# A change to a kernel

A Trainium2 kernel in raw Bass. Each change is traced through the code before it is run; then its result is given, and at the end why.

## The inputs

From the reference program:

~~~python
D_MODEL = 1024
BATCH = 1
SEQ = 512
DEPTH = 1
HEAD_DIM = 64
RWKV_HEADS = 8
RWKV_DIM = RWKV_HEADS * HEAD_DIM
LORA_W = 64
LORA_A = 64
LORA_G = 128
RWKV_COLS = 3 * RWKV_DIM + LORA_W + LORA_A + LORA_G
ATTN_PATTERNS = ((128, 1), (512, 4), (2048, 16))
ATTN_HEADS_PER_GROUP = 4
ATTN_HEADS = ATTN_HEADS_PER_GROUP * len(ATTN_PATTERNS)
ATTN_DIM = ATTN_HEADS * HEAD_DIM
ATTN_COLS = 3 * ATTN_DIM
ATTN_OUT_DIM = ATTN_HEADS_PER_GROUP * HEAD_DIM
ROT_DIM = HEAD_DIM // 4
ROPE_THETA = 500000.0
N_BRANCH = 2
IN_COLS = RWKV_COLS + ATTN_COLS + N_BRANCH * D_MODEL
MOE_GROUPS = 4
EXPERTS_PER_GROUP = 8
N_EXPERTS = MOE_GROUPS * EXPERTS_PER_GROUP
TOP_K_INNER = 2
D_EXPERT = D_MODEL // 2
MOE_BLOCK = 128
NORM_EPS = 1e-6
GN_EPS = 64e-5
DEPTH_2 = 2
CHUNK = 64
N_HEADS_A = 8
N_IDX_HEADS = 8
D_IDX = 64
TOPK_MAX = 256
Q_BLOCK = 128
N_HEADS_B = 8
N_PAST_CHUNKS = 8
BAND = (N_PAST_CHUNKS + 1) * CHUNK
REL_LO = -(CHUNK - 1)
REL_HI = 256
N_REL = REL_HI - REL_LO + 1
EPS = 1e-6
def setup_inputs(seed=0):
    out = dict(first_inputs(seed))
    for name, value in second_inputs(seed + 1).items():
        if name != "x":
            out[name + "_2"] = value
    return out
def setup_inputs(seed=0):
    import zlib
    import numpy as np
    out = dict(_drawn_inputs(seed))
    spreads = {}
    factors = {'gn_w': 2.832,
     'q_norm_g': 8.0,
     'k_norm_g': 8.0,
     'b_merge': 4.344,
     'b_router_group': 4.395,
     'b_router_expert': 3.527,
     'g_mix_2': 8.0,
     'b_in_2': 7.071,
     'qn_a_2': 8.0,
     'kn_a_2': 8.0,
     'qn_b_2': 8.0,
     'kn_b_2': 8.0,
     'rel_bias_2': 8.0,
     'g_ffn_2': 6.74}
    for name, (base, spread) in spreads.items():
        noise = np.random.default_rng([zlib.crc32(name.encode()), seed]).standard_normal(out[name].shape)
        drawn = base * np.exp(spread * noise) if base else spread * noise
        out[name] = jnp.asarray(drawn.astype(out[name].dtype))
    for name, factor in factors.items():
        out[name] = (out[name] * factor).astype(out[name].dtype)
    return out
~~~

## The kernel

This version passes the check below. Parts that the changes do not touch are left out, as marked.

~~~python
import itertools
from contextlib import ExitStack
import numpy as np
import concourse.bass as bass
from concourse import mybir
F32 = mybir.dt.float32
I32 = mybir.dt.int32
F32R = mybir.dt.float32r
BF16 = mybir.dt.bfloat16
ALU = mybir.AluOpType
ACT = mybir.ActivationFunctionType
AX = mybir.AxisListType.X
M, AD, SU, MX = ALU.mult, ALU.add, ALU.subtract, ALU.max
# ... lines 14 to 76 left out
    def up(self, name, *label, by=1):
        self.counts[name] = self.counts.get(name, 0) + by
        if label:
            self.also(name, *label)
        return self.handle(name), by
# ... lines 82 to 86 left out
    def at(self, *label):
        if not self.known:
            return None, 0
        name, value = self.known[label]
        return self.handle(name), value
    def now(self, name):
        return self.handle(name), self.counts.get(name, 0)
# ... lines 94 to 104 left out
class Engine:
    def __init__(self, e):
        self.e, self.seen = e, {}
    def wait_ge(self, sem, value):
        if value > 0 and self.seen.get(id(sem), 0) < value:
            self.seen[id(sem)] = value
            self.e.wait_ge(sem, value)
    def branch(self, flag):
        return self.e.If(self.e.value_load(flag, min_val=0, max_val=1024) > 0)
    def matmul(self, *a, **k):
        return self.e.matmul(*a, **k)
    def transpose(self, *a, **k):
        return self.e.transpose(*a, **k)
    def activation(self, *a, **k):
        return self.e.activation(*a, **k)
    def tensor_tensor(self, *a, **k):
        return self.e.tensor_tensor(*a, **k)
    def tensor_scalar(self, *a, **k):
        return self.e.tensor_scalar(*a, **k)
    def scalar_tensor_tensor(self, *a, **k):
        return self.e.scalar_tensor_tensor(*a, **k)
# ... lines 126 to 131 left out
    def tensor_copy(self, *a, **k):
        return self.e.tensor_copy(*a, **k)
# ... lines 134 to 157 left out
HP = [slice(0, 64), slice(64, 128)]
NW, NH = 4, 3
BASE = 16512
AT_CON, AT_COLB, AT_SMALL, AT_X, AT_H, AT_RING, AT_HALF, AT_FREE, TOP = (0, 1808, 2096, 2816, 6912, 15104, 19200, 25344,
                                                                       53200)
SIDE_BANKS = (4, 5, 6, 7)
GEMM_BANKS = (0, 1, 2, 3)
def program(nc, T, out):
    ctx = ExitStack()
    marks = Marks(nc, ctx)
    up, landed, also, at, now = marks.up, marks.landed, marks.also, marks.at, marks.now
    psum = ctx.enter_context(nc.psum_tensor("psum", [128, 8, 512], F32))
    def bank(i):
        return psum[:, i, :]
# ... lines 172 to 222 left out
    def tile_view(buf, n):
        w, nk, _ = tiles[n]
# ... lines 225 to 242 left out
    for L in range(2):
# ... lines 244 to 251 left out
        G_gate2.append(chunks_of(w2, [((3784, 2760)[n] + half * 512 + q * 256, 256) for half in range(2)
# ... lines 253 to 255 left out
        part = []
        for k0, chs in zip((0, 12), FF):
            ups = [(c0, w, [chunks_of(wgu, [(u * 2816 + c0, w)])[0] for u in range(2)]) for c0, w in chs]
            nk = sum(w for _, w in chs) // 128
            part.append((ups, nk, chunks_of(wdn[k0 * 128:(k0 + nk) * 128, :], HALVES)))
        G_ffn.append(part)
# ... lines 262 to 268 left out
    rk = Area(AT_FREE)
    US = rk("US", 14, 512)
    yH = [sb(f"yH{p}", AT_FREE + (8 + p) * 512, 512, dt=F32R) for p in range(4)]
    yL = [sb(f"yL{p}", AT_FREE + (4 + p) * 512, 512, dt=F32R) for p in range(4)]
    gup, Vn1, gnw, gnb = rk("gup", 512), rk("Vn1", 512), rk("gnw", 4, 64), rk("gnb", 4, 64)
    zr = Area(AT_RING + 3 * 1024, AT_HALF)
    Vn = [zr("Vn0", 512), Vn1]
    z_rope, z_ss, z_g = zr("z_rope", 3, 2 * 8 * 8), zr("z_ss", 4, 8), {who: zr(f"z_g{who}", 16) for who in ("q", "k")}
    Zst = sb("Zst", AT_HALF + 4096, 4, 512)
    bon, mean, var = rk("bon", 8), rk("mean", 8), rk("var", 8)
    AT_LATE = rk.lo
    lora, omka, om = rk("lora", 2, 512), rk("omka", 4), rk("om", 14)
# ... lines 281 to 318 stand in the diff
    v_rows = nc.dram_tensor("v_rows", [512, 768], F32).ap()
    qk_rows = nc.dram_tensor("qk_rows", [2, 6, 128, 512], F32).ap()
    gate_rows = nc.dram_tensor("gate_rows", [4, 4, 128, 512], F32).ap()
    qT, kT = sb("qT", AT_HALF + 2048, 6, 512), sb("kT", AT_H + 5120, 6, 512)
    toe = sb("toe", AT_H, 640)
    Vrow, Vmid, Vres = sb("Vrow", AT_H + 1024, 4, 256), sb("Vmid", AT_H + 2048, 3, 256), sb("Vres", AT_H + 3072, 4, 512)
# ... lines 325 to 340 left out
    e1, o1, o2, t32, inv = ex("e1", 4, 32), ex("o1", 4, 32), ex("o2", 4, 32), ex("t32", 4, 32), ex("inv", 4, 4)
# ... lines 342 to 394 left out
    MODULATION = [(m_in0, m_acc0, m_turn0, 512), (m_in1, m_acc1, m_turn1, 1024)]
    n4_xn, n4_ht = sb("n4_xn", AT_FREE, 4, 1024), sb("n4_ht", AT_FREE + 4096, 2, 512)
    TURN_BANKS, OUT_BANKS, GATE_BANKS = (4, 5), (6, 7), (2, 3)
    class Attention:
# ... lines 399 to 420 left out
        def end(self, u):
# ... lines 422 to 441 left out
    def attention1_order():
# ... lines 443 to 457 left out
        for t in range(20):
# ... lines 459 to 470 left out
            for step, *which in special.get(t, []):
                if step in ("joint", "permute", "spread"):
                    banks[step, *which] = turn_bank(),
                yield step, *which, *banks.get((step.removesuffix("_out"), *which), ())
    jobs = []
    for kind in ("b", "a"):
        for hp in range(4):
            for tb in range(4):
# ... lines 479 to 488 left out
                jobs.append(dict(pieces=[piece_], c=tb * 128, out=o, first=tb == 0, end=tb == 3, tb=tb, hp=hp,
                                 key=(kind, hp), acc=hp % 2))
    A2 = []
    for L in range(2):
        b2s = Area(at_scratch)
        A2.append(Attention(f"a2{L}", jobs, b2s, b2s, 512, 4, 3, 2, ((0, 1), (0, 1))))
    stage2 = [b2s(f"stage2{i}", 512) for i in range(2)]
    SLOT_PARTS = ((0, 2), (2, 16))
# ... lines 497 to 503 stand in the diff
        for n, (tag, ci, ch) in enumerate(WOVEN):
            for ti in range(len(ch.tiles)):
                for j in range(4):
                    yield [("gemm", n, ti, j)] + ([("spill", *full)] if full else [])
                    full = (n, j) if ti == len(ch.tiles) - 1 else None
# ... lines 509 to 514 left out
    EARLY = ("cum", "cl", "gain", "key", "kds", "Kt", "ka", "Bb", "Aa")
    def early_steps(pr):
# ... lines 517 to 520 left out
        for x in EARLY:
            for d in range(2):
                yield "early", pr, d, x
    def front_order():
        early = lambda *xs: [("early", 0, d, x) for x in xs for d in range(2)]
        after = {(0, 0): [],
                 (0, 1): [("U", 0), ("shift", 12), ("shift", 13)],
                 (1, 0): [("x",)],
                 (1, 1): [("tables",), ("lora", 0, 0, 0)],
                 (1, 2): [("lora", 0, 0, 1), ("early", 0, 0, "cum")],
                 (1, 3): [("U", 1), ("lora", 0, 1, 0), ("shift", 4), ("kk", 0, "squares")],
                 (2, 0): [("lora", 0, 1, 1), ("early", 0, 1, "cum"), ("kk", 0, "sums"), ("shift", 5)],
                 (2, 1): [("kk", 0, "root")] + early("cl") + [("shift", 6)],
                 (2, 2): [("kk", 0, "inverse")] + early("gain", "key") + [("shift", 7)],
# ... lines 535 to 541 stand in the diff
            for ti in range(len(ch.tiles)):
                yield "rkv", ci, ti
                yield from after[ci, ti]
    def recurrence_order():
        woven, events, sums = woven_steps(), [], []
        def more():
# ... lines 548 to 552 left out
            for x in next(woven, []):
                yield x
                if x[0] == "spill" and WOVEN[x[1]][0] in "qk":
                    assert not events
                    sums.append(x[1:])
        def event(bank_free):
            if events and (bank_free or events[0][0] != "turn"):
                yield events.pop(0)
        yield from front_order()
        for n in range(8):
            yield from more()
            if n == 3:
                yield "values", 0
        for pr in range(4):
            i0 = 5 if pr else 8
            if pr:
                yield "begin", pr
# ... lines 570 to 586 stand in the diff
                    yield from x
            else:
                for _ in range(2):
# ... lines 590 to 602 stand in the diff
                yield from event(False)
            for x in early:
                yield x
        assert not events and not sums
    BETWEEN = {**{1 + i: ("norming", 3, i) for i in range(9)}, 11: ("gated", 3), 12: ("gated_out", 3), 13: ("turned", 3),
               14: ("turned_out", 3)}
# ... lines 609 to 611 left out
    HEADS = {"qi": (Zq, 8, 1), "ki": (ks[:, :, 128:192], 1, 0), "ka": (ks[:, :, 0:64], 1, 0), "qa": (vb, 8, 2),
# ... lines 613 to 668 left out
    def tensor_program(pe):
        free = {b: [] for b in range(8)}
        def clear(b):
            for label in free[b]:
                pe.wait_ge(*at(*label))
# ... lines 674 to 678 left out
        def gemm_tile(tag, ci, ch, ti, banks, stay, pair, ready=None):
            _, k0, nk = ch.tiles[ti]
# ... lines 681 to 685 left out
        def gemm_rows(tag, ci, ch, ti, banks, pair, ready):
            n, k0, nk = ch.tiles[ti]
            H, L = tile_view(halfH[half_of[n]], n), tile_view(halfL[half_of[n]], n)
# ... lines 689 to 708 left out
        def gemm_bank(tag, ci, ch, ti, j, banks, stay, pair, ready=None):
            n, k0, nk = ch.tiles[ti]
            H, L = tile_view(halfH[half_of[n]], n), tile_view(halfL[half_of[n]], n)
# ... lines 712 to 792 left out
        def each(o, left, right):
            for c in range(8):
                cc = slice(c * 64, c * 64 + 64)
                for h in HP:
                    i = pe.matmul(o[h, cc], left[h, cc], right[h, cc], start=True, stop=True)
            return i
        def turned(o, x):
            for c in range(8):
                cc = slice(c * 64, c * 64 + 64)
                for h in HP:
                    i = pe.matmul(o[h, cc], x[h, cc], ist[h, :], start=True, stop=True)
            return i
        def rkv_tile(ci, ti):
            run(gemm_tile("rkv", ci, G_rkv[ci], ti, GEMM_BANKS, "weights", x_of, lambda k: ("n1", "L", k)))
        def rw_kk(pr, x):
            if x == "sums":
                pe.wait_ge(*at("masks"))
                pe.wait_ge(*at("kk2", pr))
                clear(Y_BANK)
                for t in range(4):
                    i = pe.matmul(bank(Y_BANK)[:, 2 * t:2 * t + 2], SL[0]["t1"][:, t * 128:(t + 1) * 128],
                                  K("blk")[:, 0:128:64], start=True, stop=True)
                i.then_inc(*up("rw_pe", "kk_sum", pr))
                free[Y_BANK] = [("kk_sqrt", pr)]
            if x == "spread":
                clear(Y_BANK)
                pe.wait_ge(*at("kk_inverse", pr))
                for t in range(4):
                    for h in range(2):
                        i = pe.matmul(bank(Y_BANK)[HP[h], t * 128:(t + 1) * 128],
                                      kk_n[:, t, h:h + 1].to_broadcast([128, 64]), ident, start=True, stop=True)
                i.then_inc(*up("rw_pe", "kk_spread", pr))
                free[Y_BANK] = [("kk_normed", pr)]
        def rw_lora(pr, d, n):
            b, h, name = ADA_BANK, HP[n], ("lw", "a")[n]
# ... lines 828 to 830 left out
            pe.matmul(bank(b), lora[h, d, pr * 128:(pr + 1) * 128], US[h, 12, :], start=True,
                      stop=True).then_inc(*up(f"rw_pe{d}", "pe", pr, d, name))
            free[b] = [("ev", pr, d, name)]
        def rw_values(pr):
            b = ADA_BANK
            clear(b)
            pe.wait_ge(*at("us", 8 + pr))
            turned(bank(b), US[:, 8 + pr, :]).then_inc(*up("rw_pe", "v_turned", pr))
# ... lines 839 to 856 stand in the diff
                clear(b)
# ... lines 858 to 871 stand in the diff
            b = CHAIN_BANKS[0][1]
            clear(b)
            pe.wait_ge(*at("rk2", pr))
            for c in range(8):
                for h in HP:
                    i = pe.matmul(bank(b)[h, c:c + 1], SL[0]["t1"][h, c * 64:c * 64 + 64], col("rk", pr)[h, :],
                                  start=True, stop=True)
            i.then_inc(*up("rw_pe", "bonus", pr))
            free[b] = [("bon", pr)]
# ... lines 881 to 918 stand in the diff
                i.then_inc(*up("rw_pe", "Y_done", pr))
                free[Y_BANK] = [("Y", pr)]
        def rw_gemm(n, ti, j):
            tag, ci, ch = WOVEN[n]
            gemm_bank(tag, ci, ch, ti, j, GEMM_BANKS, "weights" if tag == "g" else "tokens", x_of)
        def a1_turn(who, ci, j):
            turn(("a1", who, ci), Zst, j, Y_BANK, ("a1", who, ci, "rope"), [("a1", who, ci, "o", j)])
        def rw_gated(pr):
            b = CHAIN_BANKS[0][1]
            clear(b)
            for c in range(8):
                for h in range(2):
                    i = pe.matmul(bank(b)[HP[h], c * 64:c * 64 + 64], US[:, 13, c * 64:c * 64 + 64],
                                  gup[:, (2 * pr + h) * 64:(2 * pr + h) * 64 + 64], start=True, stop=True)
            i.then_inc(*up("rw_pe", "gate", pr))
            free[b] = [("Y_gated", pr)]
        def rw_turned(pr):
            b = CHAIN_BANKS[1][1]
            clear(b)
            pe.wait_ge(*at("Y_gated", pr))
            turned(bank(b), US[:, pr, :]).then_inc(*up("rw_pe", "y_turned", pr))
# ... lines 940 to 1171 left out
        def expert_up(j):
            u = j % 2
            pe.wait_ge(*at("XT", j, 1))
            for n in range(2):
# ... lines 1176 to 1178 left out
                for k in range(8):
                    for h in range(2):
                        W = wslot[(6 * j + 2 * n + h) % 8].rearrange("p (k n) -> p k n", k=8)
# ... lines 1182 to 1190 left out
        def expert_down(j):
# ... lines 1192 to 1209 left out
            for n in range(2):
                for k in range(4):
                    for h in range(2):
                        W = wslot[(6 * j + 4 + h) % 8].rearrange("p (k n) -> p k n", k=4)
# ... lines 1214 to 1260 left out
        def projection(L):
            tag, n_side = f"p{L}", 0
            ready = {"ki": "twice", "ka": "twice", "qi": "rope", "qa": "rope", "qb": "scale", "kb": "scale"}
            for step, *args in projection_order(L):
# ... lines 1265 to 1270 left out
                if step == "turn":
# ... lines 1272 to 1274 left out
                    Z = Zk if who in ("ki", "ka") else HEADS[who][0]
                    turn((tag, who), Z, j, b, (tag, who, ready[who]), [(tag, who, "o", j)])
                if step == "score":
                    tb, hp = args
                    bs, w = [SIDE_BANKS[(n_side + h) % 4] for h in range(2)], (tb + 1) * 128
# ... lines 1280 to 1356 left out
    def scalar_program(ac):
# ... lines 1358 to 1415 left out
        def raw_norm(tag, xn, ht, shift, spare, first, second, first_tile, last):
# ... lines 1417 to 1432 left out
            for k in range(8):
                ac.wait_ge(*at(tag, "ht", k))
                ac.activation(hH[:, k, :], ht[:, k % 2, :], IDENT, bias=shift(k)).then_inc(*up("norm_act", tag, "H", k))
# ... lines 1436 to 1441 left out
        def rw_kk(pr, x):
            if x == "root":
                ac.wait_ge(*at("kk_sum", pr))
                ac.activation(kk_n.rearrange("p t h -> p (t h)"), bank(Y_BANK)[:, 0:8], SQRT).then_inc(*up("rw_act", "kk_sqrt", pr))
        def rw_lora(pr, d, n):
            name = ("lw", "a")[n]
            ac.wait_ge(*at("pe", pr, d, name))
            ac.activation(SL[d][name], bank(ADA_BANK), SIG,
                          bias=col(("wd0", "ag0")[n], 4 * d + pr)).then_inc(*up(f"rw_act{d}", "ev", pr, d, name))
        def rw_values(pr):
# ... lines 1452 to 1456 left out
            ac.activation(Vn[pr % 2], bank(ADA_BANK), COPY).then_inc(*up("rw_act", "Vn", pr))
        def rw_early(pr, d, x):
            A, s = f"rw_act{d}", SL[d]
            if x == "cum":
                ac.wait_ge(*at("ev", pr, d, "cum"))
                ac.activation(s["e1"], s["cum"], EXP, scale=-DECAY).then_inc(*up(A, "ev", pr, d, "e1"))
                ac.activation(s["e3"], s["cum"], EXP, scale=DECAY).then_inc(*up(A, "ev", pr, d, "e3"))
            if x == "cl":
# ... lines 1465 to 1480 stand in the diff
                ac.wait_ge(*at("var_ms", pr))
                ac.activation(var, var, SQRT).then_inc(*up("rw_act", "var_root", pr))
        def rw_turned(pr):
            ac.wait_ge(*at("y_turned", pr))
            ac.activation(yH[pr], bank(CHAIN_BANKS[1][1]), COPY).then_inc(*up("rw_act", "yH", pr))
        spilled, turned_last = [0], [None]
# ... lines 1487 to 1515 left out
        def a1_ms(who, ci):
            ac.wait_ge(*at("a1", who, ci, "ms"))
            H = 8 - 4 * ci
            ac.activation(z_ss[:, :, 0:H], z_ss[:, :, 0:H], SQRT).then_inc(*up("hd_act", "a1", who, ci, "root"))
        def a1_turn(who, ci, j):
# ... lines 1521 to 1523 left out
            src = bank(Y_BANK)
            if 4 * ci + j >= 2:
                o, src = o.rearrange("p (r i) -> p r i", r=4), src.rearrange("p (i r) -> p r i", r=4)
# ... lines 1527 to 1550 left out
        def attention(A):
            for t in range(A.n + A.lag + 5):
                yield t
                if t < A.n and A.last(t):
# ... lines 1555 to 1558 left out
                    for h in range(2):
                        S = A.S[:, n % A.n_s, h, 0:A.width[n]]
# ... lines 1561 to 1563 left out
                if 0 <= u < A.n:
# ... lines 1565 to 1568 left out
                    if A.joint(u):
                        o = A.PT[:, u % A.n_p, :, 0:w]
                        src = bank(TURN_BANKS[u % 2])[:, 0:2 * w].rearrange("p (h x) -> p h x", h=2)
                    else:
                        o, src = A.PT[:, u % A.n_p, 0, 0:w], bank(TURN_BANKS[0])[:, 0:w]
                    ac.activation(o, src, COPY).then_inc(*up("at_act", A.tag, "pt", u, 0))
# ... lines 1575 to 1785 left out
    def vector_program(ve):
# ... lines 1787 to 1831 left out
        def raw_norm(tag, xn, ht, scale, shift, banks, first_tile, last, between=None):
# ... lines 1833 to 1919 left out
        def rw_kk(pr, x):
            t1 = SL[0]["t1"]
            if x == "squares":
                for d in range(2 if pr else 0):
                    ve.wait_ge(*at("ev", pr - 1, d, "Aa"))
                ve.wait_ge(*at("us", 4 + pr))
                ve.tensor_scalar(kk, US[:, 4 + pr, :], col("kk", pr), None, M).then_inc(*up(R_))
                ve.wait_ge(*now(R_))
                ve.tensor_tensor(t1, kk, kk, M).then_inc(*up(R_, "kk2", pr))
# ... lines 1929 to 1933 left out
            if x == "spread":
                ve.wait_ge(*at("kk_spread", pr))
                ve.tensor_tensor(kk, kk, bank(Y_BANK), M).then_inc(*up(R_, "kk_normed", pr))
        def rw_early(pr, d, x):
            D, s = f"rw_dve{d}", SL[d]
            ve.wait_ge(*now(D))
            if x == "cum":
                ve.wait_ge(*at("ev", pr, d, "lw"))
                if d == 0:
                    j = ve.tensor_tensor_scan(s["cum"], K("reset"), s["lw"], 0.0, M, AD)
                else:
                    j = ve.tensor_tensor_scan(s["cum"][:, ::-1], K("reset"), s["lw"][:, ::-1], 0.0, M, AD)
                j.then_inc(*up(D, "ev", pr, d, "cum"))
            elif x == "cl":
                ve.tensor_tensor(s["lw"], s["cum"], s["lw"], SU).then_inc(*up(D, "ev", pr, d, "cl"))
            elif x == "gain":
                ve.wait_ge(*at("ev", pr, d, "a"))
                ve.wait_ge(*now(R_))
                ve.tensor_scalar(s["t1"], s["a"], col("ka", pr), omka[:, pr:pr + 1], M, AD).then_inc(*up(D))
            elif x == "key":
                ve.tensor_tensor(s["t1"], s["t1"], US[:, 4 + pr, :], M).then_inc(*up(D))
            elif x == "kds":
                if d == 0:
                    ve.wait_ge(*now(R_))
                    ve.tensor_copy(kds, s["t1"]).then_inc(*up(D))
                else:
                    ve.wait_ge(*now("rw_dve0"))
                    ve.tensor_tensor(kds, kds, s["t1"], AD).then_inc(*up(D))
            elif x == "Kt":
                ve.wait_ge(*at("ev", pr, d, "e3"))
                ve.tensor_tensor(s["Kt"], s["t1"], s["e3"], M).then_inc(*up(D))
            elif x == "ka":
                ve.wait_ge(*now(R_))
                ve.tensor_tensor(s["t1"], kk, s["a"], M).then_inc(*up(D))
            elif x == "Bb":
# ... lines 1969 to 1975 stand in the diff
                ve.wait_ge(*at("Y_done", pr - 1))
            ve.wait_ge(*at("us", pr))
            for d in range(2):
                D, R, e1 = f"rw_dve{d}", G_[d]["R"], SL[d]["e1"]
                ve.wait_ge(*at("ev", pr, d, "e1"))
                ve.tensor_copy(ends[d], e1[:, 63:512:64] if d == 0 else e1[:, 0:512:64]).then_inc(*up(D))
                ve.tensor_tensor(R, US[:, pr, :], e1, M).then_inc(*up(D, "ev", pr, d, "R"))
        def rw_prep(pr, d, i):
# ... lines 1984 to 1990 stand in the diff
                if name == "Dt":
                    ve.tensor_tensor(by_chunk(s["Lt"]), by_chunk(b), repeat_rows(K(("OU", "OL")[d]), 8),
                                     M).then_inc(*up(D, "ev", pr, d, "Lt"))
            elif i == 13:
                ve.wait_ge(*now(D))
                ve.tensor_tensor(by_chunk(s["R0"]), by_chunk(s["Dt"]), repeat_rows(ist, 8),
                                 AD).then_inc(*up(D, "ev", pr, d, "R0"))
            elif i >= 14:
# ... lines 1999 to 2011 stand in the diff
                    ve.tensor_tensor(s["t1"], US[:, pr, :], kds, M).then_inc(*up(R_, "rk2", pr))
        def rw_bonus(pr):
            ve.wait_ge(*at("bonus", pr))
            ve.tensor_copy(bon, bank(CHAIN_BANKS[0][1])[:, 0:8]).then_inc(*up(R_, "bon", pr))
        def rw_loop(pr, d, s, part):
# ... lines 2017 to 2036 stand in the diff
                if s:
                    ve.scalar_tensor_tensor(out=Sn, in0=bn, scalar=end, in1=sp_[d], op0=M,
                                            op1=AD).then_inc(*up(D, "S", pr, d, s))
                else:
                    ve.tensor_scalar(Sn, bn, end, None, M).then_inc(*up(D, "S", pr, d, s))
        def rw_norming(pr, i):
            Y, t3 = US[:, pr, :], US[:, 4 + pr, :]
            Yc, tc = by_chunk(Y), by_chunk(t3)
            ve.wait_ge(*now(R_))
            if i == 0:
                ve.wait_ge(*at("Y_done", pr))
                ve.tensor_copy(Y, bank(Y_BANK)).then_inc(*up(R_, "Y", pr))
            elif i == 1:
# ... lines 2050 to 2052 left out
            elif i == 2:
                ve.tensor_tensor(Yc, Yc, repeat_cols(mean, 64), SU).then_inc(*up(R_))
            elif i == 3:
                ve.tensor_tensor(t3, Y, Y, M).then_inc(*up(R_))
            elif i == 4:
# ... lines 2058 to 2060 left out
                ve.tensor_tensor(tc, by_chunk(Vn[pr % 2]), repeat_cols(bon, 64), M).then_inc(*up(R_, "t3", pr))
            elif i == 5:
# ... lines 2063 to 2070 left out
            elif i == 8:
                ve.tensor_tensor(Y, Y, t3, AD).then_inc(*up(R_, "Y_sum", pr))
        def rw_gated(pr):
            ve.wait_ge(*at("gate", pr))
            ve.wait_ge(*at("Y_sum", pr))
            ve.tensor_tensor(US[:, pr, :], US[:, pr, :], bank(CHAIN_BANKS[0][1]), M).then_inc(*up(R_, "Y_gated", pr))
        def rw_turned(pr):
            ve.wait_ge(*at("yH", pr))
            ve.tensor_tensor(yL[pr], bank(CHAIN_BANKS[1][1]), yH[pr].bitcast(F32), SU).then_inc(*up(R_, "yL", pr))
# ... lines 2080 to 2084 left out
        def a1_sum(who, ci, t):
            Z, H = a1_z(ci)
# ... lines 2087 to 2089 left out
        def a1_ms(who, ci):
            Z, H = a1_z(ci)
            ve.wait_ge(*now(H_))
            ve.tensor_scalar(z_ss[:, :, 0:H], z_ss[:, :, 0:H], 1.0 / 64, EPS, M, AD).then_inc(*up(H_, "a1", who, ci, "ms"))
        def a1_scale(who, ci, t):
            Z, H = a1_z(ci)
# ... lines 2096 to 2101 left out
        def a1_gain(who, ci):
            ve.wait_ge(*at("gqk_in"))
            Z, H = a1_z(ci)
            gained(Z, H, z_g[who])
        def a1_rope_(who, ci, half):
            for n in range(2):
                ve.wait_ge(*at("t1", "sin", n))
            Z, H = a1_z(ci)
# ... lines 2110 to 2138 left out
        def rope(tag, who, Z, H, tmp, half=None):
# ... lines 2140 to 2142 left out
            t1, t2 = z[:, :, :, 0:8], z[:, :, :, 8:16]
            co, si = (x[:, ts, :].unsqueeze(2).to_broadcast([128, nt, H, 8]) for x in (cs, sn))
            ve.wait_ge(*now(H_))
            ve.tensor_tensor(a, t1, co, M).then_inc(*up(H_))
# ... lines 2147 to 2149 left out
            ve.tensor_tensor(t1, t1, si, M).then_inc(*up(H_))
            ve.wait_ge(*now(H_))
            ve.tensor_tensor(t2, c, t1, AD).then_inc(*up(H_))
            ve.wait_ge(*now(H_))
            ve.tensor_tensor(t1, a, b, SU).then_inc(*up(H_, *((tag, who, "rope") if half != 0 else ())))
# ... lines 2155 to 2262 left out
        def route():
            ve.tensor_scalar(ix4, K("iota", 0, 4), -1.0, 4.0, M, AD).then_inc(*up(O_))
            ve.tensor_copy(sums16[:, 0, :], K("before")).then_inc(*up(O_))
# ... lines 2266 to 2286 left out
            for t in range(4):
                ve.max(top8[:, t, :], e1[:, t, :]).then_inc(*up(O_))
# ... lines 2289 to 2291 left out
            for t in range(4):
                ve.match_replace(o2[:, t, :], find[:, t, :], e1[:, t, :], SENT).then_inc(*up(O_))
# ... lines 2294 to 2324 left out
        def shares():
            ve.memset(find[:, :, 1:2], -SENT).then_inc(*up(O_))
            ve.wait_ge(*now(O_))
            for t in range(4):
                ve.match_replace(o1[:, t, :], find[:, t, :], e1[:, t, :], SENT).then_inc(*up(O_))
# ... lines 2330 to 2352 left out
            left, rest = over, (o1, o2)
            for c in range(3):
                ve.wait_ge(*now(O_))
                ve.tensor_copy(share[:, c, :], left.rearrange("p a b -> p (a b)")).then_inc(*up(O_, *(("share",) * (c == 2))))
                if c < 2:
# ... lines 2358 to 2360 left out
                    left = rest[c]
# ... lines 2362 to 2369 left out
        def slot_shares():
# ... lines 2371 to 2374 left out
            for h in range(2):
                ve.tensor_copy(gslot[HP[h], :], shared[HP[h], :, h]).then_inc(*up(O_, *(("gslot",) * h)))
# ... lines 2377 to 2472 left out
        def projection(L):
            tag, n_side, n_r, D = f"p{L}", 0, 0, H_
            for step, *args in projection_order(L):
                who = args[0] if args else None
                Z, H, _ = HEADS.get(who, (None, None, None))
# ... lines 2478 to 2690 left out
    def pool_program(po):
# ... lines 2692 to 2699 left out
        for h in range(2):
            for buf, src in ((gnw, "gnw"), (gnb, "gnb")):
                row = T[src][h:h + 1, :].to_broadcast([64, 256]).rearrange("p (a b) -> p a b", a=4)
                po.dma_start(buf[HP[h], :, :], row).then_inc(*landed("lora"))
        also("lora", "lora_in")
        po.dma_start(t_pi, T["pos1"]).then_inc(*landed("pos1", "t1", "pos_in"))
        po.wait_ge(*at("lsplit", FIRST_WOVEN - 1))
        for who, src in (("q", "q_norm_g"), ("k", "k_norm_g")):
            po.dma_start(z_g[who], T[src][:, 0:16].to_broadcast([128, 16])).then_inc(*landed("gqk"))
        also("gqk", "gqk_in")
        def modulation(L, n):
            m_in, _, _, w = MODULATION[L]
# ... lines 2712 to 2726 left out
        po.wait_ge(*at("Y_done", 3))
# ... lines 2728 to 2797 left out
    def sync_program(sp):
        def load(n):
# ... lines 2800 to 2803 left out
            for src, o in pieces:
                dst = tile_view(ring[r], n)[:, :, o:o + src.shape[-1]]
                sp.dma_start(dst, src.rearrange("(k p) n -> p k n", p=128)).then_inc(*landed(f"ring{r}"))
            also(f"ring{r}", "tile_in", n)
        def expert_tile(i):
            j, part, h = i // 6, i % 6 // 2, i % 2
            src = T[("w_gate", "w_up", "w_down")[part]][0, 2 * j + h]
            nk = (8, 8, 4)[part]
            dst, src = wslot[i % 8].rearrange("p (k n) -> p k n", k=nk), src.rearrange("(p k) n -> p k n", p=128)
            if i in (8, 9):
                sp.wait_ge(*at("gate_half"))
                sp.dma_start(dst[:, 0:4, :], src[:, 0:4, :]).then_inc(*landed(f"wslot{i % 8}"))
# ... lines 2816 to 2821 left out
            sp.dma_start(dst, src).then_inc(*landed(f"wslot{i % 8}", "expert_in", i))
        def second_halves():
            sp.wait_ge(*at("gu", 0, 0))
            for i in (8, 9):
                dst = wslot[i % 8].rearrange("p (k n) -> p k n", k=8)
                src = T["w_up"][0, i - 6].rearrange("(p k) n -> p k n", p=128)
                sp.dma_start(dst[:, 4:8, :], src[:, 4:8, :]).then_inc(*landed(f"wslot{i % 8}", "expert_in", i))
# ... lines 2829 to 2894 left out
    with ctx:
        block = ctx.enter_context(nc.Block())
        @block.tensor
        def _(e):
            tensor_program(Engine(e))
        @block.vector
        def _(e):
            vector_program(Engine(e))
        @block.scalar
        def _(e):
            scalar_program(Engine(e))
        @block.gpsimd
        def _(e):
            pool_program(Engine(e))
        @block.sync
        def _(e):
            sync_program(Engine(e))
def kernel(**inputs):
# ... lines 2913 to 2947 left out
    T = {k: nc.dram_tensor(f"in_{k}", x.shape, mybir.dt.from_np(x.dtype), kind="ExternalInput").ap()
# ... lines 2949 to 2953 left out
~~~

## The check

Each version is built for the chip and then run in the instruction-level simulator with its race detector on. The run must end, and the outputs must be finite and agree with the reference within bounds. A version can fail by a data race, a semaphore race, a deadlock, NaN or inf, wrong values, a read of memory that it has not written, or a refusal by the build. The simulator fills memory that was never written with NaN and refuses most reads of bytes that still belong to an earlier tile.

## Change 1, to the kernel above

~~~diff
--- before.py
+++ after.py
@@ -281,38 +281,40 @@
     rk.lo += -rk.lo % 16
     U = sb("U", rk.lo, 14, 514)
     n1_xn = sb("n1_xn", 44000, 4, 1024)
-    OUTS = ("R", "W1T", "U1", "Mrb", "Mrk", "Bn", "Kn")
+    OUTS = ("R", "H", "Mrb", "Mrk", "Bn", "Kn")
     G_ = [{}, {}]
-    for n, d in [("R", 0), ("W1T", 0), ("Bn", 1), ("Mrb", 0), ("Mrk", 0), ("Bn", 0), ("Kn", 0),
-                 ("R", 1), ("W1T", 1), ("U1", 1), ("Mrb", 1), ("Mrk", 1), ("U1", 0), ("Kn", 1)]:
+    for n, d in [("R", 0), ("Ab", 0), ("Bn", 1), ("Mrb", 0), ("Mrk", 0), ("Bn", 0), ("Kn", 0),
+                 ("R", 1), ("Ab", 1), ("H", 1), ("Mrb", 1), ("Mrk", 1), ("H", 0), ("Kn", 1)]:
         G_[d][n] = rk(f"{n}{d}", 512)
     ends = [rk(f"ends{d}", 8) for d in range(2)]
     kk_n = rk("kk_n", 4, 2)
     st = [rk(f"st{d}", 2, 64) for d in range(2)]
     sp_ = [rk(f"sp{d}", 64) for d in range(2)]
     SA = [rk(f"SA{d}", 64) for d in range(2)]
+    Wt = [rk(f"Wt{d}", 64) for d in range(2)]
     m_in0, m_acc0, m_turn0 = [rk(f"m_in0{i}", 512) for i in range(2)], rk("m_acc0", 512), rk("m_turn0", 512)
     stage = [rk(f"stage{i}", 512) for i in range(2)]
     spare = [rk(f"slot{i}", 512) for i in range(14)] + [sb(f"slot{14 + i}", AT_X + 512 * i, 512) for i in range(8)]
     kk, kds = spare[20], spare[21]
-    SL = []
+    SL, AB = [], []
     for d in range(2):
         s = spare[10 * d:10 * d + 10]
-        SL.append(dict(lw=s[0], cum=s[1], a=s[2], e3=s[3], t1=s[4], Aa=s[5], Bb=s[6], Kt=s[7], An=s[8], e1=s[9],
-                       MakT=s[0], Dm=s[1], Dt=s[2], Lt=s[3], R0=s[4], D2=s[5], Dt2=s[6], D4=s[7], R1=s[9],
-                       QT=s[2], GT=s[6], H=s[1], KV=s[5]))
+        SL.append(dict(lw=s[0], cum=s[1], a=s[2], e3=s[3], t1=s[4], Bb=s[6], Kt=s[7], MakT=s[8], e1=s[9],
+                       Dm=s[1], Dt=s[2], Lt=s[3], R0=s[4], Dt2=s[6], D4=s[7], R1=s[9], QT=s[2], GT=s[6]))
+        AB.append((s[5], G_[d]["Ab"]))
     PRODS = [("Dt2", "Dm", "Dt", None, "Dt"), ("D2", "Dt", "Dm", None, "Dt"), ("R0a", "D2", "R0", "R0", "D2"),
              ("D4", "Dt2", "D2", None, "D2"), ("R1a", "D4", "R0", "R0", "D4"), ("R1b", "D4", "R1", "R0", "R1a"),
              ("R1c", "D4", "R1", "R0", "R1b"), ("QT", "R1", None, None, "R1c"), ("GT", "Lt", "QT", None, "QT"),
-             ("Ha", "GT", "R1", "R1", "GT"), ("Hb", "GT", "H", "R1", "Ha"), ("KV", "MakT", "Vn", None, "GT"),
-             ("Hc", "GT", "H", "R1", "Hb"), ("U1", "H", "KV", None, "Hc"), ("W1T", "An", "H", None, "Hc")]
-    BY_ACT = ("Dt2", "D2", "D4", "QT", "GT", "KV", "U1", "W1T")
+             ("Ha", "GT", "R1", "R1", "GT"), ("Hb", "GT", "H", "R1", "Ha"), ("Hc", "GT", "H", "R1", "Hb")]
+    BY_ACT = ("Dt2", "D2", "D4", "QT", "GT")
     INTO = {"R0a": "R0", "R1a": "R1", "R1b": "R1", "R1c": "R1", "Ha": "H", "Hb": "H", "Hc": "H"}
     MASKS = [("MakT", "Kt", "Aa", ("US", "LS")), ("Mrb", "Bb", "R", ("UI", "LI")), ("Mrk", "Kt", "R", ("UI", "LI")),
              ("Dm", "Aa", "Bb", ("DL", "DU")), ("Dt", "Bb", "Aa", ("DU", "DL"))]
     CHAIN_BANKS = ((4, 4), (5, 5))
     Y_BANK, ADA_BANK = 6, 7
-    def piece(d, name):
+    def piece(pr, d, name):
+        if name in ("Aa", "D2"):
+            return AB[d][(pr + (name == "D2")) % 2]
         return G_[d][name] if name in OUTS else SL[d][name]
     oH = [sb(f"oH{n}", AT_FREE + n * 512, 512, dt=F32R) for n in range(2)]
     oL = [sb(f"oL{n}", AT_FREE + 1024 + n * 512, 512, dt=F32R) for n in range(2)]
@@ -497,7 +499,7 @@
     TURN = {"qi": (qiT, None), "ki": (kiT, None), "ka": (kaT, 1), "qa": (qaT, 0), "qb": (qbT, 2), "kb": (kbT, 3)}
     def gain_of(L, g):
         return None if g is None else col(f"gab{L}", g) if g % 2 else g8[:, 1 + 2 * L + g // 2:2 + 2 * L + g // 2]
-    TURNS = [("An", "Aa"), ("Bn", "Bb"), ("Kn", "Kt")]
+    TURNS = [("Bn", "Bb"), ("Kn", "Kt")]
     N_PREP = 14 + len(PRODS)
     def woven_steps():
         full = None
@@ -535,7 +537,7 @@
                  (2, 3): [("kk", 0, "spread")] + early("kds") + [("U", 2), ("shift", 0)] + early("Kt"),
                  (3, 0): early("ka", "Bb", "Aa"),
                  (3, 1): [("begin", 0), ("shift", 1), ("shift", 2)],
-                 (3, 2): [("prep", 0, d, i) for i in (5, 6) for d in range(2)] + [("shift", 3)],
+                 (3, 2): [("prep", 0, d, 6) for d in range(2)] + [("shift", 3)],
                  (3, 3): [("prep", 0, d, 7) for d in range(2)] + [("U", 3)] +
                          [("shift", j) for j in (8, 9, 10, 11)]}
         for ci, ch in enumerate(G_rkv):
@@ -570,17 +572,18 @@
             for i in range(i0, N_PREP):
                 for d in range(2):
                     yield "prep", pr, d, i
-                if (i - 4) * 19 // 24 > (i - 5) * 19 // 24:
+                if (i - 4) * 19 // 21 > (i - 5) * 19 // 21:
                     yield from more()
                 if pr < 3 and i < i0 + 5:
                     yield "kk", pr + 1, ("squares", "sums", "root", "inverse", "spread")[i - i0]
                 if pr and 5 <= i < 14:
                     yield "norming", pr - 1, i - 5
-                if pr and i in (25, 27):
-                    yield ("gated", "turned")[(i - 25) // 2], pr - 1
-                for _ in range(2 if not pr and i in (16, 20, 24) else 1):
+                if pr and i in (21, 23):
+                    yield ("gated", "turned")[(i - 21) // 2], pr - 1
+                for _ in range(2 if i in ((16, 20, 24), (6, 8, 10, 12))[pr > 0] else 1):
                     yield "ada",
-                yield from event(i > 8)
+                for _ in range(1 + (i % 4 == 0)):
+                    yield from event(i > 8)
             yield "bonus", pr
             if pr == 3:
                 for x in woven:
@@ -590,13 +593,13 @@
                     yield from more()
             early = early_steps(pr + 1) if pr < 3 else iter([])
             for s in range(8):
-                for part in range(2):
+                for part in range(3):
                     for d in range(2):
                         yield "loop", pr, d, s, part
-                        x = next(early, None)
+                        x = next(early, None) if part != 1 else None
                         if x:
                             yield x
-                    if pr < 3:
+                    if pr < 3 and part != 1:
                         yield from more()
                 if pr == 3 and s in (2, 4):
                     yield ("mods", "mods_out")[s // 2 - 1],
@@ -839,18 +842,18 @@
             free[b] = [("Vn", pr)]
         def rw_prep(pr, d, i):
             b = CHAIN_BANKS[d][i % 2]
-            if 5 <= i < 8:
-                name, src = TURNS[i - 5]
+            if 6 <= i < 8:
+                name, src = TURNS[i - 6]
                 clear(b)
                 pe.wait_ge(*at("ev", pr, d, "Aa"))
-                turned(bank(b), piece(d, src)).then_inc(*up(f"rw_pe{d}", "pe", pr, d, name))
+                turned(bank(b), piece(pr, d, src)).then_inc(*up(f"rw_pe{d}", "pe", pr, d, name))
                 free[b] = [("ev", pr, d, name)]
             elif 8 <= i < 13:
                 name, left, right, _ = MASKS[i - 8]
                 clear(b)
                 if right == "R":
                     pe.wait_ge(*at("ev", pr, d, "R"))
-                each(bank(b), piece(d, left), piece(d, right)).then_inc(*up(f"rw_pe{d}", "pe", pr, d, name))
+                each(bank(b), piece(pr, d, left), piece(pr, d, right)).then_inc(*up(f"rw_pe{d}", "pe", pr, d, name))
                 free[b] = [("ev", pr, d, "Lt" if name == "Dt" else name)]
             elif i >= 14:
                 name, left, right, _, after = PRODS[i - 14]
@@ -858,14 +861,10 @@
                 pe.wait_ge(*at("ev", pr, d, after))
                 if name == "R0a":
                     pe.wait_ge(*at("ev", pr, d, "R0"))
-                if name == "KV":
-                    pe.wait_ge(*at("Vn", pr))
-                if name == "W1T":
-                    pe.wait_ge(*at("ev", pr, d, "An"))
                 if right is None:
-                    j = turned(bank(b), piece(d, left))
+                    j = turned(bank(b), piece(pr, d, left))
                 else:
-                    j = each(bank(b), piece(d, left), Vn[pr % 2] if right == "Vn" else piece(d, right))
+                    j = each(bank(b), piece(pr, d, left), piece(pr, d, right))
                 j.then_inc(*up(f"rw_pe{d}", "pe", pr, d, name))
                 free[b] = [("ev", pr, d, name)]
         def rw_bonus(pr):
@@ -881,38 +880,46 @@
         def rw_loop(pr, d, s, part):
             g = G_[d]
             c, cc = chunk_at(d, s)
-            Sc = st[d][:, s % 2, :]
-            bs, bn = CHAIN_BANKS[d]
-            Y = bank(Y_BANK)
+            Sc, b, Y, Aa = st[d][:, s % 2, :], CHAIN_BANKS[d][0], bank(Y_BANK), piece(pr, d, "Aa")
+            bw, ba, bn = (bank(b)[:, 64 * n:64 * n + 64] for n in range(3))
             if part == 0:
                 if s:
-                    clear(bs)
                     pe.wait_ge(*at("S", pr, d, s - 1))
-                    for h in HP:
-                        i = pe.matmul(bank(bs)[h, 0:64], g["W1T"][h, cc], Sc[h, :], start=True, stop=True)
-                    i.then_inc(*up(f"rw_pe{d}", "wS", pr, d, s))
-                    free[bs] = [("SA", pr, d, s)]
                 else:
-                    pe.wait_ge(*at("ev", pr, d, "W1T"))
+                    clear(b)
+                    pe.wait_ge(*at("Vn", pr))
+                    pe.wait_ge(*at("ev", pr, d, "MakT"))
                     pe.wait_ge(*at("ev", pr, d, "Kn"))
                     if d == 0:
                         clear(Y_BANK)
+                for h in HP:
+                    i = pe.matmul(bw[h, :], SL[d]["MakT"][h, cc], Vn[pr % 2][h, cc], start=True, stop=s == 0,
+                                  skip_group_check=True)
+                for h in HP[0:2 * (s > 0)]:
+                    i = pe.matmul(bw[h, :], Aa[h, cc], Sc[h, :], start=False, stop=True, skip_group_check=True)
+                i.then_inc(*up(f"rw_pe{d}", "wS", pr, d, s))
                 for h in HP:
                     pe.matmul(Y[h, cc], g["Mrk"][h, cc], Vn[pr % 2][h, cc], start=s == 0 and d == 0, stop=False,
                               skip_group_check=True)
                     if s:
                         pe.matmul(Y[h, cc], g["R"][h, cc], Sc[h, :], start=False, stop=False, skip_group_check=True)
                 return
-            if s < 7:
-                clear(bn)
+            if part == 1:
+                if not s:
+                    pe.wait_ge(*at("ev", pr, d, "Hc"))
+                pe.wait_ge(*at("W", pr, d, s))
+                for h in HP[0:2 * (s < 7)]:
+                    pe.matmul(bn[h, :], g["Kn"][h, cc], Vn[pr % 2][h, cc], start=False, stop=False, skip_group_check=True)
                 for h in HP:
-                    pe.matmul(bank(bn)[h, 0:64], g["Kn"][h, cc], Vn[pr % 2][h, cc], start=True, stop=False)
+                    i = pe.matmul(ba[h, :], g["H"][h, cc], Wt[d][h, :], start=False, stop=True, skip_group_check=True)
+                i.then_inc(*up(f"rw_pe{d}", "HW", pr, d, s))
+                return
             pe.wait_ge(*at("SA", pr, d, s))
+            free[b] = [("SA", pr, d, s)]
             if s < 7:
                 for h in HP:
-                    i = pe.matmul(bank(bn)[h, 0:64], g["Bn"][h, cc], SA[d][h, :], start=False, stop=True)
+                    i = pe.matmul(bn[h, :], g["Bn"][h, cc], SA[d][h, :], start=False, stop=True, skip_group_check=True)
                 i.then_inc(*up(f"rw_pe{d}", "dS", pr, d, s))
-                free[bn] = [("S", pr, d, s)]
             for h in HP:
                 i = pe.matmul(Y[h, cc], g["Mrb"][h, cc], SA[d][h, :], start=False, stop=True, skip_group_check=True)
             if s == 7 and d == 1:
@@ -1465,16 +1472,16 @@
                 ac.wait_ge(*at("ev", pr, d, "cl"))
                 ac.activation(s["lw"], s["lw"], EXP, scale=-DECAY).then_inc(*up(A, "ev", pr, d, "elw"))
         def rw_prep(pr, d, i):
-            if 5 <= i < 8:
-                name = TURNS[i - 5][0]
+            if 6 <= i < 8:
+                name = TURNS[i - 6][0]
                 ac.wait_ge(*at("us", 2))
                 ac.wait_ge(*at("pe", pr, d, name))
-                ac.activation(piece(d, name), bank(CHAIN_BANKS[d][i % 2]),
+                ac.activation(piece(pr, d, name), bank(CHAIN_BANKS[d][i % 2]),
                               COPY).then_inc(*up(f"rw_act{d}", "ev", pr, d, name))
             elif i >= 14 and PRODS[i - 14][0] in BY_ACT:
                 name = PRODS[i - 14][0]
                 ac.wait_ge(*at("pe", pr, d, name))
-                ac.activation(piece(d, name), bank(CHAIN_BANKS[d][i % 2]),
+                ac.activation(piece(pr, d, name), bank(CHAIN_BANKS[d][i % 2]),
                               COPY).then_inc(*up(f"rw_act{d}", "ev", pr, d, name))
         def rw_norming(pr, i):
             if i == 4:
@@ -1969,7 +1976,7 @@
                 ve.tensor_tensor(s["Bb"], s["t1"], s["e3"], M).then_inc(*up(D))
             else:
                 ve.wait_ge(*at("ev", pr, d, "elw"))
-                ve.scalar_tensor_tensor(out=s["Aa"], in0=kk, scalar=-1.0, in1=s["lw"], op0=M,
+                ve.scalar_tensor_tensor(out=piece(pr, d, "Aa"), in0=kk, scalar=-1.0, in1=s["lw"], op0=M,
                                         op1=M).then_inc(*up(D, "ev", pr, d, "Aa"))
         def rw_begin(pr):
             if pr:
@@ -1984,7 +1991,7 @@
             D, s, b = f"rw_dve{d}", SL[d], bank(CHAIN_BANKS[d][i % 2])
             if 8 <= i < 13:
                 name, _, _, mask = MASKS[i - 8]
-                o = piece(d, name)
+                o = piece(pr, d, name)
                 ve.wait_ge(*at("pe", pr, d, name))
                 ve.tensor_tensor(by_chunk(o), by_chunk(b), repeat_rows(K(mask[d]), 8),
                                  M).then_inc(*up(D, "ev", pr, d, name))
@@ -1999,13 +2006,13 @@
                 name, _, _, add, _ = PRODS[i - 14]
                 if name in BY_ACT:
                     return
-                o = piece(d, INTO.get(name, name))
+                o = piece(pr, d, INTO.get(name, name))
                 ve.wait_ge(*at("pe", pr, d, name))
                 if add is None:
                     ve.tensor_copy(o, b).then_inc(*up(D, "ev", pr, d, name))
                 else:
                     ve.wait_ge(*now(D))
-                    ve.tensor_tensor(o, b, piece(d, add), AD).then_inc(*up(D, "ev", pr, d, name))
+                    ve.tensor_tensor(o, b, piece(pr, d, add), AD).then_inc(*up(D, "ev", pr, d, name))
                 if (name, d) == ("R1c", 0):
                     ve.wait_ge(*now(D))
                     ve.wait_ge(*now("rw_dve1"))
@@ -2017,20 +2024,16 @@
             D = f"rw_dve{d}"
             c, cc = chunk_at(d, s)
             Sc, Sn, end = st[d][:, s % 2, :], st[d][:, (s + 1) % 2, :], ends[d][:, c:c + 1]
-            bs, bn = (bank(b)[:, 0:64] for b in CHAIN_BANKS[d])
+            bw, ba, bn = (bank(CHAIN_BANKS[d][0])[:, 64 * n:64 * n + 64] for n in range(3))
             if part == 0:
-                if s:
-                    ve.wait_ge(*at("wS", pr, d, s))
-                    ve.tensor_tensor(SA[d], bs, G_[d]["U1"][:, cc], AD).then_inc(*up(D, "SA", pr, d, s))
-                    if s < 7:
-                        ve.wait_ge(*at("S", pr, d, s - 1))
-                        ve.tensor_scalar(sp_[d], Sc, end, None, M).then_inc(*up(D))
-                else:
-                    ve.wait_ge(*now(D))
-                    ve.wait_ge(*at("ev", pr, d, "U1"))
-                    if pr:
-                        ve.wait_ge(*at("Y_done", pr - 1))
-                    ve.tensor_copy(SA[d], G_[d]["U1"][:, cc]).then_inc(*up(D, "SA", pr, d, s))
+                ve.wait_ge(*at("wS", pr, d, s))
+                ve.tensor_copy(Wt[d], bw).then_inc(*up(D, "W", pr, d, s))
+                if 0 < s < 7:
+                    ve.wait_ge(*at("S", pr, d, s - 1))
+                    ve.tensor_scalar(sp_[d], Sc, end, None, M).then_inc(*up(D))
+            elif part == 1:
+                ve.wait_ge(*at("HW", pr, d, s))
+                ve.tensor_copy(SA[d], ba).then_inc(*up(D, "SA", pr, d, s))
             elif s < 7:
                 ve.wait_ge(*at("dS", pr, d, s))
                 ve.wait_ge(*now(D))
~~~

### Trace

1. Hunks in order.
 - Layout: `OUTS` drops W1T and U1 and gains H. `G_` gets `Ab` in the W1T slots and `H` in the U1 slots. `Wt` is added (2 x 64 words). MakT moves to s[8]. Aa and D2 go through `AB`, chosen by `piece(pr, d, name)`. PRODS goes from 15 to 12 entries, and KV, U1 and W1T leave BY_ACT.
 - TURNS drops An, so turns run at i = 6, 7.
 - Order: front preps, the `more`, `ada` and `event` rates, gated/turned at i = 21, 23, and three loop parts.
 - PE prep: indices shift, the KV and W1T waits go. PE loop: one bank per d with column blocks bw, ba, bn.
 - ACT and DVE: `piece` calls. DVE loop: Wt copy, SA copy from ba, and the U1 and Y_done waits go.

2. Space. The total sits near the limit, so it is added from the printed lines.
 - In words, taking `Area` as unpadded: 25344 + 7168 (US) + 1024 (gup, Vn1) + 512 (gnw, gnb) + 24 + 1024 + 4 + 14 = 35114, rounded to 35120.
 - `G_` 14 x 512 gives 42288, ends 42304, kk_n 42312, st 42568, sp 42696, SA 42824, Wt 42952, m_in0 43976, m_acc0 44488, m_turn0 45000, stage 46024, 14 slots 53192.
 - TOP is 53200, so 8 words (32 bytes) remain. In bytes 16512 + 4 x 53192 = 229280, below 229376.
 - Does the 128-word shift create an overlap with `n1_xn` at 44000..48096? m_in0 ends at 43976, still below it. m_acc0 (43848..44360 before) and slots 0 to 4 overlapped it already. The set of overlapping names is the same.

3. U overlays `G_`. D2 for pr 0 now lands early, at i = 15, in Ab0 (offset 512..1024, U rows 0, 1) and Ab1 (4096..4608, U rows 7, 8). Could ACT overwrite U rows not yet shifted? ACT already waits `us` 2 for the low rows. For row 8, PE runs `rw_values(0)` with `at("us", 8 + pr)` at n == 3, before prep 8, and ACT waits PE's D2. H is written by DVE from i = 23, over rows 8, 9 and 11, 12. Mrk1 already touches rows 10, 11 at i = 10. All shifts stand in the front order, before these steps.

4. Aa/D2 alternation.
 - pr 0: Aa in s[5], D2 in Ab. pr 1: Aa in Ab, D2 in s[5]. pr 3: as pr 1.
 - In loop pr, PE reads `AB[pr % 2]` while the early step for pr+1 writes `AB[(pr + 1) % 2]`, which held D2(pr). D2's last readers are R0a and D4, and DVE has since waited for `pe` Hc.
 - D2(pr+1) overwrites Aa(pr): ACT waits `pe` D2 of pr+1, a PE increment behind the s = 7 reads. Matmuls complete in order on TensorE, as the Trainium skill's "TensorE: Matmul & The Clock Gate" states. No conflict.

5. MakT in s[8] must live through the loop. Early writes use s[0], s[1], s[2], s[3], s[4], s[6], s[7], s[9] and AB; none uses s[8]. MakT(pr+1) is written after `pe` MakT of pr+1, behind the last loop read. H now sits in `G_`, outside the early set. Early cum and e1 overwrite Dm and R1; R1's last reader is DVE's own Hc add, and `e1` on ACT waits DVE's cum.

6. Algebra. Old: SA = W1T^T S + U1, with W1T = An^T H = Aa H and U1 = H^T MakT^T V. So SA = H^T(Aa^T S + MakT^T V). New: bw = MakT^T V + Aa^T S, ba = H^T Wt. The two are equal, with the operand orientation as printed.

7. PSUM bits, bank 4, d = 0.
 - s = 0, part 0: bw `start=True` for each h (quadrants 0-1, then 2-3) clears the bank's bits there. `HP[0:0]` is empty and `stop` is True.
 - Part 1: Kn into bn with start False finds clear bits and overwrites; ba the same. Part 2: Bn into bn accumulates on set bits.
 - s = 3: both MakT matmuls start before the Aa ones, and each start clears only its own half's quadrants, so no clear of a half's bits falls between the two writes of that half. The clear also removes bn's bits, after `at("S", pr, d, 2)`. s = 7: bn is untouched and ba overwrites.
 The "PSUM — Partial Sum Buffer" page of the Trainium skill gives exactly this clear-per-bank-and-quadrant rule, so one start per step serves the three blocks.

8. Bank collisions. DVE reads bw; PE's next write to bank 4 is part 1, behind `at("W", pr, d, s)`. DVE reads ba; PE's bn write waits `at("SA", ...)`. DVE reads bn; the next part 0 waits S. At s = 7 nothing reads bn, and `free[b] = [("SA", pr, d, s)]` covers the next prep. At s = 0 `clear(b)` waits Hc for d = 1; for d = 0 it waits `bon`, and bonus itself waited Hc.

9. Removed waits.
 - `Y_done` before SA at s = 0 protected Mrb's reads of SA by the previous pair. SA is now written after `HW` of this pair, a later PE increment, so those reads are complete. Wt likewise: its rewrite waits `wS`, issued behind the old `HW`.
 - Vn's wait moved to part 0, s = 0, ahead of the first Vn read. An had one reader, W1T, also gone. Mrb and Mrk were awaited through `clear` of the shared bank.
 - DVE's sp_ still waits S(s-1), and part 2 still waits `now(D)`.

10. Rates.
 - `more`: pr 0 old 19 - 2 = 17, new 19 - 2 = 17; pr > 0 19 and 19; loop 16 and 16.
 - Early slots: 32 in both. `ada`: old 24 + 3 x 24 = 96; new 18 + 3 = 21, plus 3 x (21 + 4) = 75, total 96. Its split across pairs is no longer 24 each. The ada body is left out, so whether it keeps a PSUM group open across a lora step cannot be read.

11. Events. Could the doubled event bring a "turn" between `sums` and `root` of kk on Y_BANK, where `clear` would wait on an ACT step standing later? For pr > 0 those are i = 6, 7, and turns need i > 8; spread at 9 precedes its event. For pr 0 sums is i = 9, when only about ten woven steps have run. A spill needs the last k-tile of a q or k chunk and many non-turn events after it, so a turn there looks remote. WOVEN itself is left out. The `assert not events` at a spill gets 23 or 26 slots where 21 or 24 stood.

12. Gated/turned at 21 and 23 follow norming 8 at i = 13. Their bank is taken with `clear`, and prep 22 waits `Y_gated`, which DVE does in the same order. Prep 5 is now empty on PE, ACT and DVE alike.

13. Weighing. No fault was followed to its end. The riskiest new access is the three blocks sharing one bank, closed by `pe.wait_ge(*at("W", pr, d, s))`, the SA wait and the S wait, with the single start clearing the bits. What remains uncertain is hidden: the ada body, event pacing and Area padding with 8 words spare. The forecast is a pass.

Verdict before the run: it passes the check (chance of passing: 82 in 100).

### Result

The version passed the check. It also gave the right result on a Trainium2 chip.

## Why change 1 passed

A near version failed with a data race:

~~~text
PsumBankConflict: PSUM bank conflict (core 0): DVE READ(psum) and the earlier PE WRITE(psum) both use PSUM bank 4, partitions 0-31, and nothing orders them: the earlier instruction is PE instruction #1225 and engine DVE is only synchronized with PE instructions through #1224.
Prior Instruction I-1674 :  PE Matmult out=[dt.float32@psum_set+2176:[[4096, 64], [1, 64]]] in=[dt.float32@Vn0_97_set:[[512, 64], [1, 64]], dt.float32@Kn0_117_set:[[512, 64], [1, 64]]] start_tensor_calc=True stop_tensor_calc=False tile_size=(64, 64) tile_position=(0, 0) 
[cut]
~~~

From that version to this one:

~~~diff
--- before.py
+++ after.py
@@ -885,5 +885,5 @@
             if part == 0:
                 if s:
-                    pe.wait_ge(*at("W", pr, d, s - 1))
+                    pe.wait_ge(*at("S", pr, d, s - 1))
                 else:
                     clear(b)
@@ -894,9 +894,8 @@
                         clear(Y_BANK)
                 for h in HP:
-                    i = pe.matmul(bw[h, :], SL[d]["MakT"][h, cc], Vn[pr % 2][h, cc], start=True, stop=s == 0)
-                if s:
-                    pe.wait_ge(*at("S", pr, d, s - 1))
-                    for h in HP:
-                        i = pe.matmul(bw[h, :], Aa[h, cc], Sc[h, :], start=False, stop=True)
+                    i = pe.matmul(bw[h, :], SL[d]["MakT"][h, cc], Vn[pr % 2][h, cc], start=True, stop=s == 0,
+                                  skip_group_check=True)
+                for h in HP[0:2 * (s > 0)]:
+                    i = pe.matmul(bw[h, :], Aa[h, cc], Sc[h, :], start=False, stop=True, skip_group_check=True)
                 i.then_inc(*up(f"rw_pe{d}", "wS", pr, d, s))
                 for h in HP:
@@ -910,10 +909,9 @@
                     pe.wait_ge(*at("ev", pr, d, "Hc"))
                 pe.wait_ge(*at("W", pr, d, s))
+                for h in HP[0:2 * (s < 7)]:
+                    pe.matmul(bn[h, :], g["Kn"][h, cc], Vn[pr % 2][h, cc], start=False, stop=False, skip_group_check=True)
                 for h in HP:
-                    i = pe.matmul(ba[h, :], g["H"][h, cc], Wt[d][h, :], start=True, stop=True)
+                    i = pe.matmul(ba[h, :], g["H"][h, cc], Wt[d][h, :], start=False, stop=True, skip_group_check=True)
                 i.then_inc(*up(f"rw_pe{d}", "HW", pr, d, s))
-                if s < 7:
-                    for h in HP:
-                        pe.matmul(bn[h, :], g["Kn"][h, cc], Vn[pr % 2][h, cc], start=True, stop=False)
                 return
             pe.wait_ge(*at("SA", pr, d, s))
@@ -921,5 +919,5 @@
             if s < 7:
                 for h in HP:
-                    i = pe.matmul(bn[h, :], g["Bn"][h, cc], SA[d][h, :], start=False, stop=True)
+                    i = pe.matmul(bn[h, :], g["Bn"][h, cc], SA[d][h, :], start=False, stop=True, skip_group_check=True)
                 i.then_inc(*up(f"rw_pe{d}", "dS", pr, d, s))
             for h in HP:
~~~

bw, ba and bn of one direction share one PSUM bank, which PE writes and DVE reads in turn, so every PE write there must be ordered against each DVE read.

The easiest place to break is part 1. PE issues the `Kn` matmuls into bn, then the `H` matmuls into ba, and only the last `H` matmul carries `HW`. DVE's `ve.tensor_copy(SA[d], ba)` waits on `HW`, and PE's next write to the bank waits on `SA`.

In the near version the `Kn` matmuls stood after the `HW` increment. Its message names a PE write at 2176 with operands `Vn0` and `Kn0`: bank 4 starts at 2048, so 128 words in is bn. DVE was synchronized only through #1224, and #1225 came after. The DVE read is likely the copy of ba; the message names only `psum`. Different columns do not help: the collision rule, in the message and the Trainium skill's "PSUM — Partial Sum Buffer" page, goes by bank and quadrant.

Part 0 is guarded likewise: waiting `S` of s - 1 instead of `W` puts the `MakT` write behind the read of bn; the read of ba is already behind PE's own `SA` wait in part 2 of the step before. `W` alone would leave the read of bn open (not run separately).

Since `Kn` now precedes `H`, `H` needs `start=False`. By that page a start there would clear bn's bits, and `Bn` would overwrite the `Kn` product (not run).

The trace in hindsight. The forecast was right. Step 8 decided it: it pairs each DVE read of bw, ba and bn with the wait before PE's next write to that bank, which is the near version's fault. Step 7 adds why one start per half in each trip serves all three blocks. The counts recompute: 15 to 12 products, 53192 words against 53200, 229280 bytes, 96 ada slots, 23 or 26 event slots. 

Step 10 left the ada body open and step 11 leaned on the unprinted WOVEN ("looks remote"); step 2 assumed an unpadded `Area`. The pass settles these for the simulator's build and order. The separately reported chip run shows the right result there.

To carry over. When several column blocks of one PSUM bank replace separate banks, check that every PE write to the bank is issued no later than the matmul whose increment releases the DVE read, or waits for that read. Then check that no start falls between two matmuls that accumulate in a sibling block.
